# A change to a kernel

A Trainium2 kernel in raw Bass. Each change is traced through the code before it is run; then its result is given, and at the end why.

## The inputs

From the reference program:

~~~python
D_MODEL = 1024
BATCH = 1
SEQ = 512
DEPTH = 1
CHUNK = 64
EPS = 1e-6
RWKV_HEAD = 64
RWKV_HEADS = 8
RWKV_WIDTH = RWKV_HEADS * RWKV_HEAD
DECAY_LORA = 64
ICLR_LORA = 64
GATE_LORA = 128
GN_EPS = 64e-5
MLSTM_HEADS = 4
MLSTM_DK = 64
MLSTM_DV = 128
MLSTM_QK = MLSTM_HEADS * MLSTM_DK
MLSTM_WIDTH = MLSTM_HEADS * MLSTM_DV
CONV_WIDTH = 4
GATE_SOFTCAP = 15.0
MIX_WIDTH = RWKV_WIDTH + MLSTM_WIDTH
RWKV_COLS = 3 * RWKV_WIDTH + DECAY_LORA + ICLR_LORA + GATE_LORA
MLSTM_COLS = 2 * MLSTM_QK + 2 * MLSTM_WIDTH + 2 * MLSTM_HEADS
IN_COLS = RWKV_COLS + MLSTM_COLS
N_GROUPS = 4
EXPERTS_PER_GROUP = 8
N_EXPERTS = N_GROUPS * EXPERTS_PER_GROUP
TOP_K = 2
D_EXPERT = 256
D_CONV = D_MODEL
CONV_WIDTH_2 = 31
SSM_EXPAND = 2
D_INNER = SSM_EXPAND * D_MODEL
HEAD_DIM = 64
N_SSM_HEADS = D_INNER // HEAD_DIM
D_STATE = 128
SSM_CONV_WIDTH = 4
D_XBC = D_INNER + 2 * N_GROUPS * D_STATE
D_FF = ((8 * D_MODEL // 3 + 255) // 256) * 256
NORM_EPS = 1e-6
LN_EPS = 1e-5
def setup_inputs(seed=0):
    out = dict(first_inputs(seed))
    for name, value in second_inputs(seed + 1).items():
        if name != "x":
            out[name + "_2"] = value
    return out
def setup_inputs(seed=0):
    import zlib
    import numpy as np
    out = dict(_drawn_inputs(seed))
    spreads = {}
    factors = {'ada_b': 4.462,
     'mix_norm_w': 7.935,
     'rwkv_w_up': 22.04,
     'rwkv_k_k': 200.0,
     'rwkv_k_a': 4.494,
     'rwkv_gn_w': 64.0,
     'rwkv_gn_b': 200.0,
     'mlstm_conv_b': 200.0,
     'mlstm_i_b': 64.0,
     'mlstm_hn_w': 64.0,
     'ffn_norm_w': 31.816,
     'moe_b_group': 64.0,
     'moe_b_router': 64.0,
     'b_ada_mix_2': 5.571,
     'conv_dw_b_2': 8.0,
     'conv_ln_w_2': 3.976,
     'conv_ln_b_2': 35.732,
     'ssm_conv_b_2': 8.0,
     'd_skip_2': 8.0,
     'ssm_norm_w_2': 3.068,
     'b_ada_ffn_2': 4.781,
     'rwkv_w0': 8.0,
     'mlstm_conv_w': 8.0,
     'mlstm_f_b': 8.0}
    for name, (base, spread) in spreads.items():
        noise = np.random.default_rng([zlib.crc32(name.encode()), seed]).standard_normal(out[name].shape)
        drawn = base * np.exp(spread * noise) if base else spread * noise
        out[name] = __import__('jax').numpy.asarray(drawn.astype(out[name].dtype))
    for name, factor in factors.items():
        out[name] = (out[name] * factor).astype(out[name].dtype)
    return out
~~~

## The kernel

This version passes the check below. Parts that the changes do not touch are left out, as marked.

~~~python
from contextlib import ExitStack
import numpy as np
import concourse.bass as bass
from concourse import mybir
ALU = mybir.AluOpType
ACT = mybir.ActivationFunctionType
F32 = mybir.dt.float32
F32R = mybir.dt.float32r
AX = mybir.AxisListType
P = 128
T = 512
D = 1024
LN_EXP = "natural_log_exp_and_others"
KD = D // P
TT = T // P
# ... lines 16 to 18 left out
PAD = 4
TP = T + PAD
RW = 4
# ... lines 22 to 39 left out
COLUMNS = [
# ... lines 41 to 43 left out
    ("rwkv_k_k", 4), ("rwkv_k_a", 4), ("rwkv_r_k", 4), ("rwkv_gn_w", 4), ("rwkv_gn_b", 4),
# ... lines 45 to 80 left out
GOES_ON = {
# ... lines 82 to 107 left out
    "moe_w15": ("y_rwkv", 3),
# ... lines 109 to 135 left out
    "ln_square": ("gate_r", 4),
# ... lines 137 to 139 left out
    "ffn_silu": ("r_tok", 16),
# ... lines 141 to 160 left out
    "x_ffn2": ("inv", 48),
# ... lines 162 to 169 left out
    "norm_mix2_scaled": ("norm_mix_scaled", 8),
    "norm_mix2_h": ("norm_mix_h", 8),
    "norm_ffn2_square": ("norm_ffn_square", 8),
    "norm_ffn2_sum": ("norm_mix2_sum", 1),
    "norm_ffn2_std": ("norm_mix2_std", 1),
    "norm_ffn2_scaled": ("norm_mix2_scaled", 8),
    "norm_ffn2_h": ("norm_mix2_h", 8),
    "norm_out2_square": ("norm_out_square", 8),
    "norm_out2_sum": ("norm_out_sum", 1),
    "norm_out2_std": ("norm_out_std", 1),
    "norm_out2_h": ("group_exp", 1),
    "h_turned": ("r_turned", 16),
    "ranks_done": ("pairs_done", 16),
    "down_done": ("ox_done", 40),
    "combine_turned": ("xox_done", 48),
    "rows_turned": ("w_done", 4),
    "sparse_down": ("bv_done", 8),
    "y_turned": ("u_done", 8),
    "group_exp": ("prod", 40),
    "second_exp": ("gn_square", 4),
    "h_tok": ("gn_std", 5),
    "logits": ("router_gain", 2),
    "picks_ranked": ("r_ready", 16),
    "slots_done": ("ranks_done", 1),
    "group_arg": ("bv", 8),
    "second_arg": ("u", 8),
    "assigned": ("sa", 16),
    "totals": ("r_state_sum", 7),
    "combine": ("split_first", 6),
    "slots": ("ones", 1),
# ... lines 200 to 206 stand in the diff
    "x_kept": ("h_stored0", 32),
    "x_back": ("h_stored1", 32),
    "h_stored0": ("mod_landed2", 128),
    "h_stored1": ("mod_landed3", 128),
    "norm_mix2_hi": ("norm_mix_hi", 8),
    "conv_lo": ("y_state_done", 8),
    "conv_hi": ("new_state_done", 7),
    "merged_lo": ("ws_done", 8),
    "dt_hi": ("y_in_done", 8),
    "dt_lo": ("gn_mean_done", 4),
    "merged_hi": ("router_sum", 2),
    "sparse_prod": ("down_done", 0),
    "act_turned": ("combine_turned", 0),
    "sparse_y": ("y_lo", 7),
    "expert_in": ("y_hi", 9),
    "sparse_silu": ("gates_hi", 1),
    "norm_ffn_added": ("level", 48),
    "norm_ffn2_added": ("norm_ffn_added", 6),
    "norm_out2_added": ("norm_ffn2_added", 6),
    "two_heads": ("totals", 1),
    "y_picked": ("gates_lo", 1),
    "combine_stored": ("gathered0", 0),
}
class Steps:
    def __init__(self, engine, semaphore):
        self.engine, self.semaphore, self.count = engine, semaphore, 0
    def mark(self, instruction):
        instruction.then_inc(self.semaphore, 1)
        self.count += 1
    def wait(self):
        self.engine.wait_ge(self.semaphore, self.count)
def two_block_program(nc, x_d, w_d, mod_w_d, c_d, col_d, con_d, sma_d, lora_d, combine_d, h_d, y_d, x_kept_d, out_d):
    with ExitStack() as ctx:
        signals = {}
        def S(name):
            while name in GOES_ON:
                name = GOES_ON[name][0]
            if name not in signals:
                signals[name] = ctx.enter_context(nc.semaphore(name))
            return signals[name]
        def at_count(name, n):
            semaphore = S(name)
            while name in GOES_ON:
                name, before = GOES_ON[name]
                n = n + before
            return semaphore, n
# ... lines 253 to 274 left out
        bank = [ctx.enter_context(nc.psum_tensor(f"bank{b}", [P, T], F32)) for b in range(8)]
        def area(offset, *shape):
            n = int(np.prod(shape))
            assert offset + n <= AW, (offset, n)
            v = arena[:, offset:offset + n]
            if len(shape) == 2:
                v = v.rearrange("p (a b) -> p a b", a=shape[0])
            if len(shape) == 3:
                v = v.rearrange("p (a b c) -> p a b c", a=shape[0], b=shape[1])
            return v
        def column(name, i=0, rows=P):
            return col[0:rows, COL[name] + i:COL[name] + i + 1]
# ... lines 287 to 361 left out
        at = {}
# ... lines 363 to 453 left out
        def act_mlstm_gates(act, steps):
# ... lines 455 to 460 left out
            act.preload_act_table_set(LN_EXP)
            act.wait_ge(*at_count("gate_raw", 2))
            steps.mark(act.activation(m_rows(f_row), m_rows(f_row), ACT.Exp, scale=-CAP))
            steps.wait()
# ... lines 465 to 473 left out
        def act_gate_weights(act):
            act.preload_act_table_set(LN_EXP)
# ... lines 476 to 489 left out
        def act_head_squares(act):
            act.wait_ge(*at_count("m_out", TT))
            for h in range(MH):
                act.activation(m_square[:, h, :], y_mlstm[:, h, :], ACT.Square).then_inc(S("m_square"), 1)
        def act_head_gains(act, steps):
# ... lines 495 to 497 left out
            steps.wait()
# ... lines 499 to 514 left out
        def dve_gate_rows(dve, steps):
# ... lines 516 to 518 left out
            steps.wait()
            steps.mark(dve.scalar_tensor_tensor(m_rows(g_row), m_rows(g_row), CAP, m_rows(b_row), ALU.mult, ALU.add))
            steps.mark(dve.tensor_scalar(w_row[0:MH, P:T:P], b_row[0:MH, P - 1:T - P:P], -1.0, None, ALU.mult))
            steps.wait()
            steps.mark(dve.tensor_tensor_scan(m_rows(max_row), m_rows(w_row), m_rows(g_row), 0.0, ALU.add, ALU.max))
            steps.mark(dve.memset(m_small[0:MH, 4:4 + TT], 0.0))
            steps.wait()
            steps.mark(dve.tensor_tensor(m_small[0:MH, 5:4 + TT], max_row[0:MH, P - 1:T - P:P], b_row[0:MH, P - 1:T - P:P], ALU.subtract))
            steps.wait()
# ... lines 528 to 585 left out
        def dve_out(dve, steps, tt):
            dve.wait_ge(*at_count("den_abs", tt + 1))
            dve.wait_ge(*at_count("exp_m_done", tt + 1))
            dve.tensor_tensor(den_max, den_abs, bank[at[("exp_m", tt)]][:, :], ALU.max).then_inc(S("den"), 1)
            dve.wait_ge(*at_count("den", tt + 1))
            steps.mark(dve.reciprocal(den_max, den_max))
            steps.wait()
            dve.wait_ge(*at_count("num_done", tt + 1))
            dve.tensor_tensor(y_mlstm[:, :, tt * P:tt * P + P], bank[at[("num", tt)]][:, :].rearrange("p (h t) -> p h t", h=MH),
                              den_max.rearrange("p (h t) -> p h t", h=MH), ALU.mult).then_inc(S("m_out"), 1)
        def dve_heads_out(dve, steps):
            for h in range(MH):
                dve.wait_ge(*at_count("m_std", h + 1))
                steps.mark(dve.scalar_tensor_tensor(y_mlstm[:, h, :], y_mlstm[:, h, :], column("mlstm_hn_w", h), m_gain[:, h, :], ALU.mult, ALU.mult))
            steps.wait()
            for h in range(MH):
                dve.tensor_tensor(y_mlstm[:, h, :], y_mlstm[:, h, :], m_proj[:, 8 + h, PAD:TP], ALU.mult).then_inc(S("y_mlstm"), 1)
        rate = area(13416, RW, T)
        b_in = area(15464, RW, T)
        kk = area(17512, RW, T)
        gate_r = area(19560, RW, T)
        bonus = area(21608, RW, T)
        sums, cum_p = area(23656, RW, T), area(23656, RW, T)
        cum_inv = rate
        v_tok_r, kk_tok = area(13416, TT, 512), hT[:, 4:8, :]
        k_and_b = [area(23656, TT, 512), hT[:, 0:4, :]]
        k_scale = bonus
        kk_sides = [area(lo, T) for lo in (25704, 26216, 19560, 20072)]
        shift_diff = area(29408, T)
        mu_off = area(29368, R_TILES)
        V0 = 6192 + 8 * TP
        w_t = area(V0, RW, T)
        v_second = area(V0 + RW * T, 2, 512)
        u_tok = area(0, TT, 512)
        r_both = [area(25704, 2 * TT, 256), area(27752, 2 * TT, 256)]
        level_t = area(4128, 2 * TT, 256)
        gn_square, gn_rate = area(4128, RW, P), area(4640, RW, P)
        gn_gated = area(5152, RW, P)
        silu_c2 = area(12384, D)
        ab = xT
        ring_words = ring[:, :, :].rearrange("p a b -> p (a b)")
        inv2 = ring_words[:, 0:8 * 512].rearrange("p (q n) -> p q n", q=8)
        prod = ring_words[:, 8 * 512:8 * 768].rearrange("p (q n) -> p q n", q=8)
        r_state = rstd[:, 1, 0:256].rearrange("p (n i) -> p n i", n=RW)
        chunk_p = rstd[:, 0, :].rearrange("p (r c x) -> p r c x", r=4, c=8)[:, :, :, 0:1]
        y_rwkv = area(6192 + 4 * TP, RW, TP)[:, :, PAD:TP]
        def chains(k):
            first = 4 * (k // 2) + k % 2
            return first, first + 2
        def n_level(l, k, x):
            return 8 * l + 2 * k + x + 1
        def n_prod(l, k, x):
            return 8 * (l - 1) + 2 * k + x + 1
        def four(x):
            return x.rearrange("p (h t) -> p h t", h=4)
        def place(q):
            return (q + 4) % 8
        def half_rows(half):
            return slice(64 * half, 64 * half + 64)
        def v_and_sa(c):
            return v_tok_r[:, c // 2, :] if c % 2 == 0 else v_second[:, c // 2 % 2, :]
        def last_rate(half):
            return bank[at[("gn_mean" if half else "gn_var", TT - 1)]][:, half * 2 * P:half * 2 * P + 2 * P]
        W_OUT = {(0, 0): 1, ("v", 0): 2, (0, 1): 3, ("v", 1): 4, (1, 0): 5, (1, 1): 6, ("v", 2): 7, ("v", 3): 8}
        def pe_decays(pe, mm, take):
            pe.wait_ge(*at_count("r_lora", 2))
            for n in range(RW):
                out = take(("decay_up", n), ("rate", n + 1))
                mm(out[:, :], lora_up[0:64, n * P:n * P + P], r_proj[0:64, WA_TILE, PAD:TP]).then_inc(S("lora_done"), 1)
            for n in range(RW):
                out = take(("a_up", n), ("r_a", n + 1))
# ... lines 657 to 667 left out
        def pe_gates_up(pe, mm, take):
            for n in range(RW):
                out = take(("g_up", n), ("gate_r", n + 1))
                mm(out[:, :], g_up[:, n * P:n * P + P], r_proj[:, G_TILE, PAD:TP]).then_inc(S("lora_done"), 1)
        def pe_rwkv(pe, mm, flip, take, out_half):
            r_f, k_f, v_f = r_proj[:, 0:4, PAD:TP], r_proj[:, 4:8, PAD:TP], r_proj[:, 8:12, PAD:TP]
            def turn(i, src, tt):
                out = take(("r_tok", i, tt), ("r_tok", 4 * i + tt + 1))
# ... lines 676 to 698 left out
            def level_zero(k):
                for x, q in enumerate(chains(k)):
                    pe.wait_ge(*at_count("level", n_level(0, k, x)))
                out = [take(("xx", 0, q), ("inv", n_level(0, k, x))) for x, q in enumerate(chains(k))]
# ... lines 703 to 710 left out
            def values(k):
                out = [take(("bv", q), ("bv", 2 * k + x + 1)) for x, q in enumerate(chains(k))]
                pe.wait_ge(*at_count("r_tok", TT))
# ... lines 714 to 718 left out
            def left(l, k):
                for x, q in enumerate(chains(k)):
                    pe.wait_ge(*at_count("level", n_level(l, k, x)))
                    pe.wait_ge(*at_count("inv", n_level(l - 1, k, x)))
# ... lines 723 to 727 left out
            def right(l, k):
                out = [take(("xx", l, q), ("inv", n_level(l, k, x))) for x, q in enumerate(chains(k))]
# ... lines 730 to 760 left out
            for s in range(20):
                if s < 19:
                    left(1 + (s + 1) // 4, (s + 1) % 4)
                right(1 + s // 4, s % 4)
                beside(s)
            def corrected(k):
                pe.wait_ge(*at_count("bv", 2 * k + 2))
                out = [take(("u", q), ("u", 2 * k + x + 1)) for x, q in enumerate(chains(k))]
                for x in range(2):
                    pe.wait_ge(*at_count("inv", n_level(5, k, x)))
                def one(x, q, rows, half, c, i):
                    return mm(out[x][half_rows(1 - rows.start // 64), c], inv2[rows, place(q), c], ab[rows, q, 256 + i * 64:256 + i * 64 + 64])
                for x, last in crossed(k, one):
                    last.then_inc(S("u_done"), 1)
            def decayed_keys(two):
                out = [take(("w_t", two, c), ("w_t", W_OUT[two, c])) for c in range(2)]
                for a in range(2):
                    for i in range(4):
                        for par in range(2):
                            q, h = 4 * two + 2 * a + par, 2 * i + par
                            for c in range(2):
                                rows = slice(64 * c, 64 * c + 64)
                                last = mm(out[c][64 * par:64 * par + 64, a * 256 + i * 64:a * 256 + i * 64 + 64],
                                          kk_tok[rows, q // 2, h * 64:h * 64 + 64], inv2[rows, place(q), i * 64:i * 64 + 64])
                                if a == 1 and i == 3 and par == 1:
                                    last.then_inc(S("w_done"), 1)
            def group_mean(tt):
                out = take(("gn_mean", tt), ("gn_centred", tt + 1) if tt < TT - 1 else ("y_last", 4))
                pe.wait_ge(*at_count("y_raw", 2 * tt + 2))
                mm(out[:, :].rearrange("p (n t) -> p n t", n=RW), head_ones, y_rwkv[:, :, tt * P:tt * P + P]).then_inc(S("gn_mean_done"), 1)
            def group_var(tt):
# ... lines 792 to 801 stand in the diff
                other = half_rows(1 - half)
                tok = slice(c * C64, c * C64 + C64)
                pe.wait_ge(*at_count("r_state", c + 1))
                pe.wait_ge(*at_count("w_t", W_OUT[c // 4, half]))
                out = [take(("ws", c, par), ("sa", 2 * c + par + 1)) for par in range(2)]
                for n in range(RW):
                    for par in range(2):
                        r = half_rows(par)
                        last = mm(out[par][other, n * 64:n * 64 + 64], w_t[r, n, tok], r_state[r, n, :])
                last.then_inc(S("ws_done"), 1)
                y = take(("y", c), ("y_raw", c + 1))
                for n in range(RW):
                    for par in range(2):
                        r = half_rows(par)
                        last = mm(y[r, n * 64:n * 64 + 64], r_state[r, n, :], r_f[r, n, tok], n == 0, False)
                last.then_inc(S("y_state_done"), 1)
                if c == 0:
                    corrected(2)
                if c == 1:
                    decayed_keys(1)
                if c >= 2:
                    out_half(0, c - 2, None, (0,))
                pe.wait_ge(*at_count("sa", 2 * c + 2))
                pe.wait_ge(*at_count("y_state_done", c + 1))
                if c < 7:
                    new = take(("new_state", c), ("r_state_sum", c + 1))
                    for n in range(RW):
                        for par in range(2):
                            h = 2 * n + par
                            last = mm(new[half_rows(par), n * 64:n * 64 + 64], k_and_b[half][:, tt, h * 64:h * 64 + 64], v_and_sa(c)[:, h * 64:h * 64 + 64])
                    last.then_inc(S("new_state_done"), 1)
# ... lines 833 to 855 left out
        def act_decays(act):
            act.wait_ge(*at_count("shifted", 6))
            act.wait_ge(*at_count("qk_done", TT))
            for n in range(RW):
                act.activation(kk_sides[n], x_in(4 + n), ACT.Square, scale=column("rwkv_k_k", n)).then_inc(S("kk_square"), 1)
# ... lines 861 to 866 left out
            act.preload_act_table_set(LN_EXP)
        def act_key_gains(act, steps):
# ... lines 869 to 874 left out
            steps.wait()
# ... lines 876 to 886 left out
        def act_gates_up(act):
            act.wait_ge(*at_count("kk_unit", RW))
            for n in range(RW):
                act.wait_ge(*at_count("lora_done", 2 * RW + n + 1))
                act.activation(gate_r[:, n, :], bank[at[("g_up", n)]][:, :], ACT.Copy).then_inc(S("gate_r"), 1)
        def act_rwkv(act, steps, upper_out):
            act.wait_ge(*at_count("r_ready", 3 * RW))
            def turned(i, tt):
                act.wait_ge(*at_count("r_turned", 4 * i + tt + 1))
                turn = bank[at[("r_tok", i, tt)]]
                if i < 2:
                    act.activation((v_tok_r, kk_tok)[i][:, tt, :], turn[:, :], ACT.Copy).then_inc(S("r_tok"), 1)
                    return
                for half in range(2):
                    into = k_and_b[half][half_rows(1 - half if i == 2 else half), tt, :]
                    last = act.activation(into, turn[half_rows(half), :], ACT.Copy)
                last.then_inc(S("r_tok"), 1)
            def product(l, k):
                for x, q in enumerate(chains(k)):
                    act.wait_ge(*at_count("ox_done", n_prod(l, k, x)))
                    if l > 1:
                        act.wait_ge(*at_count("xox_done", n_level(l - 1, k, x)))
                    act.activation(prod[:, q, :], bank[at[("ox", l, q)]][:, 0:256], ACT.Copy).then_inc(S("prod"), 1)
            for tt in range(TT):
                turned(0, tt)
            act.wait_ge(*at_count("c_2_landed", 16))
            act.activation(silu_c2, silu_c2, ACT.Silu).then_inc(S("silu_c"), 1)
            for k in range(4):
                for x, q in enumerate(chains(k)):
                    act.wait_ge(*at_count("bv_done", 2 * k + x + 1))
                    act.activation(ab[:, q, 256:512], bank[at[("bv", q)]][:, 0:256], ACT.Copy).then_inc(S("bv"), 1)
            product(1, 0)
# ... lines 919 to 924 stand in the diff
                    act.activation(bonus[:, n, :], bonus[:, n, :], ACT.Identity, bias=column("rwkv_gn_b", n)).then_inc(S("bonus_b"), 1)
                if s >= 8:
                    turned((s - 8) // 4 + 1, s % 4)
                if s >= 16:
                    act.wait_ge(*at_count("y_mlstm", s - 15))
                    act.activation(y_hi_r[:, RW + s - 16, :], y_mlstm[:, s - 16, :], ACT.Copy).then_inc(S("y_hi"), 1)
            def corrected(k):
                for x, q in enumerate(chains(k)):
                    act.wait_ge(*at_count("u_done", 2 * k + x + 1))
                    act.activation(u_tok[:, q // 2, :].rearrange("p (n two d) -> p n two d", n=4, two=2)[:, :, q % 2, :],
                                   four(bank[at[("u", q)]][:, 0:256]), ACT.Copy).then_inc(S("u"), 1)
            def decayed_keys(two, c):
                act.wait_ge(*at_count("w_done", 2 * two + c + 1))
                into = w_t[:, :, two * 256:two * 256 + 256].rearrange("p n (a c t) -> p n a c t", a=2, c=2)[:, :, :, c, :]
                act.activation(into, bank[at[("w_t", two, c)]][:, :].rearrange("p (a n t) -> p n a t", a=2, n=4), ACT.Copy).then_inc(S("w_t"), 1)
            def second_values(tt):
                act.activation(v_second[64:128, tt % 2, :], v_tok_r[64:128, tt, :], ACT.Copy).then_inc(S("w_t"), 1)
            def square(tt):
# ... lines 943 to 949 stand in the diff
                    act.wait_ge(*at_count("gn_scaled", tt))
                r = gn_rate[:, :, :].rearrange("p n t -> p (n t)")
                steps.mark(act.activation(r, bank[at[("gn_var", tt)]][:, :], ACT.Ln, bias=column("eps_gn"), scale=1 / 64))
                steps.wait()
                act.activation(r, r, ACT.Exp, scale=-0.5).then_inc(S("gn_std"), 1)
# ... lines 955 to 966 stand in the diff
            for c in range(2 * TT):
                if c == 0:
                    corrected(2)
                if c == 1:
                    decayed_keys(1, 0)
                    decayed_keys(1, 1)
                act.wait_ge(*at_count("y_in_done", c + 1))
                act.activation(y_rwkv[:, :, c * C64:c * C64 + C64], four(bank[at[("y", c)]][:, 0:256]), ACT.Copy).then_inc(S("y_raw"), 1)
                if c == 0:
                    corrected(3)
                if c < 2:
                    upper_out(c)
                if c == 1:
                    second_values(2)
                if c == 3:
                    second_values(3)
                if c == 4:
                    upper_out(2)
                if c == 6:
# ... lines 986 to 995 stand in the diff
            act.wait_ge(*at_count("gn_scaled", TT - 1))
            r = gn_rate[:, :, :].rearrange("p n t -> p (n t)")
# ... lines 998 to 1003 stand in the diff
                act.activation(y_hi_r[:, 2 * half:2 * half + 2, (TT - 1) * P:], last_rate(half).rearrange("p (n t) -> p n t", n=2), ACT.Copy).then_inc(S("y_hi"), 1)
            upper(TT - 2)
            upper_out(5)
        def dve_shift(dve, i):
            t = R_ORDER[i]
            dve.wait_ge(*at_count("r_proj", i + 1))
            if i:
                dve.wait_ge(*at_count("shifted", i))
            else:
                dve.wait_ge(*at_count("pads", 2))
            if i >= R_PLAIN:
                later = x_in(t, 1, T - 1)
                dve.scalar_tensor_tensor(later, bank[at[("r", t)]][:, 0:T - 1], column("rwkv_mu", t), later, ALU.mult, ALU.add).then_inc(S("shifted"), 1)
                return
            dve.tensor_tensor(shift_diff, x_in(t, -1), x_in(t), ALU.subtract).then_inc(S("shift_diff"), 1)
            dve.wait_ge(*at_count("shift_diff", i + 1))
            dve.scalar_tensor_tensor(x_in(t), shift_diff, column("rwkv_mu", t), x_in(t), ALU.mult, ALU.add).then_inc(S("shifted"), 1)
        def dve_sums(dve):
            for n in range(RW):
                dve.wait_ge(*at_count("rate", n + 1))
                dve.tensor_tensor_scan(sums[:, n, :], constant("reset64", 0, T), rate[:, n, :], 0.0, ALU.mult, ALU.add).then_inc(S("rate_sums"), 1)
        def dve_key_scales(dve, steps):
            steps.mark(dve.tensor_scalar(gain[:, 0:4], col[:, COL["rwkv_k_a"]:COL["rwkv_k_a"] + 4], -1.0, 1.0, ALU.mult, ALU.add))
            steps.wait()
            for n in range(RW):
                dve.wait_ge(*at_count("r_a", n + 1))
                steps.mark(dve.tensor_scalar(k_scale[:, n, :], b_in[:, n, :], column("rwkv_k_a", n), gain[:, n:n + 1], ALU.mult, ALU.add))
            steps.wait()
        def dve_keys(dve, steps):
            for n in range(RW):
# ... lines 1034 to 1040 left out
            steps.wait()
# ... lines 1042 to 1055 left out
        def dve_rwkv(dve, steps, modulate, mod_bias, half_add):
# ... lines 1057 to 1068 left out
                masked("ab", q, [ab[:, q, :]], "strict64")
            steps.mark(dve.tensor_copy(chunk_p, cum_p[:, :, C64 - 1:T:C64]))
            dve.memset(r_state[:, :, :], 0.0).then_inc(S("r_state"), 1)
            steps.wait()
            eye = constant("eye64", 0, 64).rearrange("p (a t) -> p a t", a=1).broadcast_to([P, 8, 64])
            for k in range(4):
                for x, q in enumerate(chains(k)):
                    dve.wait_ge(*at_count("xox_done", n_level(0, k, x)))
                    dve.tensor_tensor(inv2[:, place(q), :].rearrange("p (h t) -> p h t", h=8), eye,
                                      bank[at[("xx", 0, q)]][:, :].rearrange("p (h t) -> p h t", h=8), ALU.subtract).then_inc(S("inv"), 1)
                modulate(MOD_LATE + k, MOD_LATE + k + 1)
            for s in range(20):
                l, k = 1 + s // 4, s % 4
                n = 256 if l == 5 else 512
                for x, q in enumerate(chains(k)):
                    dve.wait_ge(*at_count("xox_done", n_level(l, k, x)))
                    dve.wait_ge(*at_count("inv", n_level(l - 1, k, x)))
                    dve.tensor_tensor(inv2[:, place(q), 0:n], inv2[:, place(q), 0:n], bank[at[("xx", l, q)]][:, 0:n], ALU.subtract).then_inc(S("inv"), 1)
                if s in (0, 2, 4, 6):
                    for q in (s, s + 1):
                        masked("rp", q, [r[:, q, :] for r in r_both], "causal64")
                done = [MOD_LATE + 4 + min(20, x + sum(x > y for y in (9, 11, 13, 15))) for x in (s, s + 1)]
                modulate(*done)
            mod_bias(MOD_LATE, MOD_OUT)
            def scaled(tt):
                dve.wait_ge(*at_count("gn_std", tt + 1))
                for n in range(RW):
                    y = y_rwkv[:, n, tt * P:tt * P + P]
                    last = dve.scalar_tensor_tensor(y, y, column("rwkv_gn_w", n), gn_rate[:, n, :], ALU.mult, ALU.mult)
                last.then_inc(S("gn_scaled"), 1)
# ... lines 1099 to 1109 stand in the diff
                dve.wait_ge(*at_count("ws_done", c + 1))
                for par in range(2):
                    by_par = lambda x: x.rearrange("p (n two d) -> p n two d", n=4, two=2)[:, :, par, :]
                    dve.scalar_tensor_tensor(by_par(v_and_sa(c)[other, :]), four(bank[at[("ws", c, par)]][other, 0:256]), -1.0, by_par(u_tok[other, tt, :]),
                                             ALU.mult, ALU.subtract).then_inc(S("sa"), 1)
                if c < 7:
                    dve.wait_ge(*at_count("new_state_done", c + 1))
                    dve.wait_ge(*at_count("r_state", c + 1))
                    dve.tensor_tensor(flat, flat, bank[at[("new_state", c)]][:, 0:256], ALU.add).then_inc(S("r_state_sum"), 1)
                    dve.wait_ge(*at_count("r_state_sum", c + 1))
                    dve.tensor_tensor(r_state[:, :, :], r_state[:, :, :], chunk_p[:, :, c, :].broadcast_to([P, RW, 64]), ALU.mult).then_inc(S("r_state"), 1)
                if c == 1:
# ... lines 1122 to 1142 stand in the diff
                steps.mark(dve.tensor_tensor(last_rate(half), last_rate(half), two, ALU.mult))
            steps.wait()
            for half in range(2):
                by_n = last_rate(half).rearrange("p (n t) -> p n t", n=2)
                dve.tensor_tensor(by_n, by_n, bonus[:, 2 * half:2 * half + 2, tt * P:tt * P + P], ALU.add).then_inc(S("y_last"), 1)
            for half in range(2):
                by_n = last_rate(half).rearrange("p (n t) -> p n t", n=2)
                dve.wait_ge(*at_count("y_hi", MH + TT + half))
                dve.tensor_tensor(y_rwkv_r[:, 2 * half:2 * half + 2, tt * P:tt * P + P], by_n, y_hi_r[:, 2 * half:2 * half + 2, tt * P:tt * P + P].bitcast(F32), ALU.subtract).then_inc(S("y_last"), 1)
        def pool_rwkv(pool, steps, lower_out):
            for l in range(6):
                for k in range(4):
                    for x, q in enumerate(chains(k)):
                        if l == 0:
                            pool.wait_ge(*at_count("pairs", q + 1))
                        elif l == 1:
                            pool.wait_ge(*at_count("xox_done", n_level(0, k, x)))
                        else:
                            pool.wait_ge(*at_count("ox_done", n_prod(l - 1, k, x)))
                        pool.tensor_tensor(four(level_t[:, q, :]), four(ab[:, q, 0:256]),
                                           constant("levels", l, 64).rearrange("p (a t) -> p a t", a=1).broadcast_to([P, 4, 64]), ALU.mult).then_inc(S("level"), 1)
                    if l == 1:
                        pool.wait_ge(*at_count("bonus_out", k + 1))
                        pool.tensor_tensor(bonus[:, k, :], bonus[:, k, :], x_in(8 + k), ALU.mult).then_inc(S("bonus"), 1)
            for n in range(MH):
                pool.wait_ge(*at_count("y_hi", n + 1))
                pool.tensor_tensor(y_mlstm_r[:, n, :], y_mlstm[:, n, :], y_hi_r[:, RW + n, :].bitcast(F32), ALU.subtract).then_inc(S("y_lo"), 1)
            pool.wait_ge(*at_count("bonus_b", RW))
            pool.wait_ge(*at_count("gate_r", RW))
            lower_out(0)
# ... lines 1173 to 1186 stand in the diff
        expert_silu = area(4096, 2, 2, T)
        expert_act = expert_silu
        expert_w = area(6144, 2, T)
        logits = area(7168, TT, 36)
        one_group, masked_e = area(7376, TT, NG), area(7440, TT * NG * EG)
        chosen = area(7576, TT, EG)
        ranked = area(7616, TT, EG)
        first, second = area(7656, TT, EG), area(7696, TT, EG)
        tiny = area(10820, 12 * TT)
        combine = area(7796, TT, NE)
        combine_t = area(7936, T)
        exp_g = area(8456, TT, NG)
        rows_in = area(0, 2, D)
        rows_t = area(2048, 2, KD * P)
        sparse_silu, sparse_prod, sparse_act = area(4096, 2 * P), area(4352, 2 * P), area(4608, 2 * P)
        y_rows = area(4864, 2, D)
        h_tok = area(0, TT, D)
        router_gw = area(5200, KD, 36)
        y_pick = area(0, 2 * TT, D)
        pick2 = area(8976, 2 * TT, NE)
        pick = [pick2[:, 0:TT, :], pick2[:, TT:2 * TT, :]]
        assigned = area(9232, TT, NE)
        slot_value = area(9360, 2, 2 * TT, NE)
        totals = area(9872, NE)
        rank_of = area(9904, 2 * TT)
        flag_f = area(9920, 1)
        ranked_pick = area(10000, 2, TT * NE)
        picked, rank = area(10000, TT, NE), area(10128, TT, NE)
        slot_of = area(10300, 2 * TT, CAP_E)
        more_ring = area(11368, MORE, UNIT)
# ... lines 1217 to 1364 left out
        def first_uppers(act):
            act.preload_act_table_set(LN_EXP)
# ... lines 1367 to 1369 left out
        def dve_moe(dve, steps):
# ... lines 1371 to 1378 left out
            steps.wait()
# ... lines 1380 to 1383 left out
            def step(ins):
                steps.mark(ins)
                steps.wait()
# ... lines 1387 to 1404 left out
            steps.wait()
# ... lines 1406 to 1499 left out
        def pe_sparse(pe, mm, flip, weights):
# ... lines 1501 to 1525 left out
            def down(p):
                w = [weights(p, 8 + i) for i in range(4)]
                pe.wait_ge(*at_count("sparse_act", p + 1))
                for half in range(2):
                    if p:
                        pe.wait_ge(*at_count("sparse_y", p * 2 + (half - 1)))
                    for i in range(4):
                        f, e = divmod(i, 2)
                        last = mm(bank[4 + half][CAP_E * e:CAP_E * e + CAP_E, :], sparse_act[:, f * P + CAP_E * e:f * P + CAP_E * e + CAP_E],
# ... lines 1535 to 1557 left out
        def act_sparse(act):
# ... lines 1559 to 1569 left out
            def act_out(p):
                act.wait_ge(*at_count("act_turned", p + 1))
                act.activation(sparse_act, bank[3][:, 0:2 * P], ACT.Copy).then_inc(S("sparse_act"), 1)
# ... lines 1573 to 1882 left out
        def act_mix2(act, steps):
# ... lines 1884 to 1919 left out
            def squares(g):
                for j in range(4):
                    act.wait_ge(*at_count("y_gated", 4 * g + j + 1))
                    act.activation(xbc_of[g % 2][:, j, :], y_ssm[:, 4 * g + j, :], ACT.Square).then_inc(S("group_square"), 1)
# ... lines 1924 to 1928 left out
            def gain_out(g):
                act.wait_ge(*at_count("group_mean", g + 1))
                steps.mark(act.activation(group_gain, group_gain, ACT.Ln))
                steps.wait()
# ... lines 1933 to 1970 left out
            steps.wait()
            steps.mark(act.activation(row_tmp[0:NE, :], row_tmp[0:NE, :], ACT.Exp, scale=-1.0))
            steps.wait()
# ... lines 1974 to 1991 left out
            for g in range(NG - 1):
# ... lines 1993 to 2008 left out
                if g:
                    act.preload_act_table_set(LN_EXP)
# ... lines 2011 to 2032 left out
            for k in range(KD):
                act.wait_ge(*at_count("ln_centred", k + 1))
                act.activation(ln_square[:, k, :], conv_y[:, k, :], ACT.Square).then_inc(S("ln_square"), 1)
# ... lines 2036 to 2039 left out
            act.preload_act_table_set(LN_EXP)
# ... lines 2041 to 2053 left out
            act.preload_act_table_set(LN_EXP)
# ... lines 2055 to 2083 left out
            act.preload_act_table_set(LN_EXP)
            merged_upper(KD - 1)
        def dve_mix2(dve, steps, modulate, mod_bias):
# ... lines 2087 to 2108 left out
            def ssm_conv(g, two):
                for tap in range(3):
                    for r in (2 * two, 2 * two + 1):
# ... lines 2112 to 2117 left out
                if two < 2:
                    turn_lower(TURN_UNITS[2 * g + two])
# ... lines 2120 to 2141 left out
            def state_out(g, tt):
                if tt:
# ... lines 2144 to 2146 left out
                    steps.wait()
# ... lines 2148 to 2192 left out
            steps.wait()
            steps.mark(dve.tensor_scalar(row_tmp[0:NE, :], row_dt[0:NE, :], a_pos[0:NE, :], None, ALU.mult))
            steps.wait()
            steps.mark(dve.tensor_tensor_scan(row_acs[0:NE, :], constant("reset128", 0, T, NE), row_tmp[0:NE, :], 0.0, ALU.mult, ALU.add))
            steps.wait()
# ... lines 2198 to 2214 left out
            for two in range(3):
                ssm_conv(0, two)
            dve.wait_ge(*at_count("ssm_cols", 2))
            for g in range(NG - 1):
# ... lines 2219 to 2248 left out
                for two in range(3):
                    ssm_conv(g + 1, two)
# ... lines 2251 to 2355 left out
        def act_ffn2(act, steps):
            def upper(n):
                act.wait_ge(*at_count("ffn_act", n + 1))
                act.activation(ffn_hi_r[:, n, :], ffn_act[:, n, :], ACT.Copy).then_inc(S("ffn_hi"), 1)
            for n in range(F_TILES):
# ... lines 2361 to 2364 left out
                if n:
                    upper(n - 1)
            act.preload_act_table_set(LN_EXP)
            upper(F_TILES - 1)
# ... lines 2369 to 2401 left out
        def act_square(act, name, k):
            act.activation(hT[:, k, :], xT[:, k, :], ACT.Square).then_inc(S(name + "_square"), 1)
# ... lines 2404 to 2408 left out
        def act_std(act, steps, name, eps="eps_norm", into=1):
            act.wait_ge(*at_count(name + "_sum", 1))
            steps.mark(act.activation(rstd[:, into, :], bank[at[(name, "sum")]][:, :], ACT.Ln, bias=column(eps), scale=1 / D))
            steps.wait()
# ... lines 2413 to 2417 left out
        def dve_norm(dve, steps, name, weight, scale, weight_2=None, between=None):
            if scale is not None:
                steps.mark(dve.scalar_tensor_tensor(gain[:, :], mod[:, scale:scale + KD], 1.0,
                                                    col[:, COL[weight]:COL[weight] + KD], ALU.add, ALU.mult))
                steps.wait()
            if weight_2 is not None:
                steps.mark(dve.tensor_tensor(gain[:, :], gain[:, :], col[:, COL[weight_2]:COL[weight_2] + KD], ALU.mult))
                steps.wait()
# ... lines 2426 to 2474 left out
        def pool_split(pool, first, count, before, homes=2):
# ... lines 2476 to 2881 left out
        def _(act):
# ... lines 2883 to 2885 left out
            act.preload_act_table_set(LN_EXP)
# ... lines 2887 to 2955 left out
            steps.wait()
            act.activation(token_rstd, token_rstd, ACT.Exp, scale=-0.5).then_inc(S("norm_ffn_std"), 1)
            act_moe(act, steps)
            for k in range(KD):
                act.wait_ge(*at_count("x_moe", k + 1))
                act.activation(x_square[:, k, :], xT[:, k, :], ACT.Square).then_inc(S("norm_out_square"), 1)
# ... lines 2962 to 2977 left out
            for half, t in enumerate(HALVES):
                act.wait_ge(*at_count("x_ffn2", KD + half))
                act.activation(hT[:, KD - 1, t], xT[:, KD - 1, t], ACT.Square).then_inc(S("norm_out2_square"), 1)
                act.wait_ge(*at_count("norm_out2_sum", half + 1))
                steps.mark(act.activation(rstd[:, 1, t], bank[at[("norm_out2", "sum", half)]][:, t], ACT.Ln, bias=column("eps_norm"), scale=1 / D))
                steps.wait()
                act.activation(rstd[:, 1, t], rstd[:, 1, t], ACT.Exp, scale=-0.5).then_inc(S("norm_out2_std"), 1)
        @block.vector
        def _(dve):
# ... lines 2987 to 3006 left out
            def early_gain(k):
# ... lines 3008 to 3011 left out
                steps.wait()
# ... lines 3013 to 3020 left out
            for k in range(KD):
                steps.wait()
# ... lines 3023 to 3067 left out
            def half_add(part, n):
                if part == 0 and n == 0:
                    dve.wait_ge(*at_count("mod", 2))
                    dve.wait_ge(*at_count("x_landed", 32))
                if part == 0 and n == 4:
                    dve.wait_ge(*at_count("x_landed", 48))
                if n % 2 == 0:
                    dve.wait_ge(*at_count("w_half", 4 * part + n // 2 + 1))
                else:
                    dve.wait_ge(*at_count("unit_done", at[("unit", "w_out", part, n)]))
                if part:
                    dve.wait_ge(*at_count("x_half", n + 1))
                dve.scalar_tensor_tensor(xT[:, n, :], bank[at[("w_out", part, n)]][:, :], mod[:, G_M + n:G_M + n + 1], xT[:, n, :],
                                         ALU.mult, ALU.add).then_inc(S("x_mix" if part else "x_half"), 1)
            dve_rwkv(dve, steps, modulate, mod_bias, half_add)
            dve.wait_ge(*at_count("mod", 4))
            steps.mark(dve.scalar_tensor_tensor(gain[:, :], mod[:, SC_F:SC_F + KD], 1.0, col[:, COL["ffn_norm_w"]:COL["ffn_norm_w"] + KD], ALU.add, ALU.mult))
            steps.wait()
# ... lines 3086 to 3089 left out
            half_add(0, 6)
            half_add(0, 7)
            for n in range(KD):
                half_add(1, n)
# ... lines 3094 to 3103 left out
        def _(pool):
# ... lines 3105 to 3108 left out
            def lower_out(j):
                u = OUT_FIRST + j
                pool.wait_ge(*at_count("split_hi", u + 1))
                pool.tensor_tensor(ring_r[:, u % RING, :], ring[:, u % RING, :], hi_unit(u).bitcast(F32), ALU.subtract).then_inc(S("split"), 1)
            pool_rwkv(pool, Steps(pool, S("pool_step")), lower_out)
            for j in range(KD // 2 + 1, KD):
                lower_out(j)
# ... lines 3116 to 3262 left out
~~~

## The check

Each version is built for the chip and then run in the instruction-level simulator with its race detector on. The run must end, and the outputs must be finite and agree with the reference within bounds. A version can fail by a data race, a semaphore race, a deadlock, NaN or inf, wrong values, a read of memory that it has not written, or a refusal by the build. The simulator fills memory that was never written with NaN and refuses most reads of bytes that still belong to an earlier tile.

## Change 1, to the kernel above

~~~diff
--- before.py
+++ after.py
@@ -200,7 +200,8 @@
     "router_gain": ("w_t", 8),
     "router_sum": ("gn_var_done", 4),
     "moe_up": ("y_raw", 8),
-    "sparse_act": ("gn_centred", 4),
+    "gn_gated": ("gn_centred", 4),
+    "sparse_act": ("gn_gated", 4),
     "norm_ffn2_hi": ("norm_mix2_hi", 8),
     "ffn_hi": ("ssm_hi", 16),
     "ffn_lo": ("ssm_lo", 16),
@@ -792,10 +793,13 @@
                 out = take(("gn_var", tt), ("gn_std", tt + 1) if tt < TT - 1 else ("y_last", 4))
                 pe.wait_ge(*at_count("gn_square", tt + 1))
                 mm(out[:, :], head_ones, gn_square[:, :, :].rearrange("p n t -> p (n t)")).then_inc(S("gn_var_done"), 1)
+            pe.wait_ge(*at_count("r_tok", 2 * TT))
+            for k in range(2):
+                for x in range(2):
+                    pe.wait_ge(*at_count("inv", n_level(5, k, x)))
+            decayed_keys(0)
             corrected(0)
             corrected(1)
-            pe.wait_ge(*at_count("r_tok", 2 * TT))
-            decayed_keys(0)
             pe.wait_ge(*at_count("r_tok", 4 * TT))
             for c in range(2 * TT):
                 tt, half = divmod(c, 2)
@@ -919,6 +923,8 @@
             for s in range(20):
                 if s < 19:
                     product(1 + (s + 1) // 4, (s + 1) % 4)
+                if s == 4:
+                    act.preload_act_table_set(LN_EXP)
                 if 8 <= s < 16 and s % 2:
                     n = (s - 8) // 2
                     act.wait_ge(*at_count("bonus", n + 1))
@@ -943,7 +949,8 @@
                 act.wait_ge(*at_count("gn_centred", tt + 1))
                 if tt:
                     act.wait_ge(*at_count("gn_var_done", tt))
-                act.activation(gn_square[:, :, :], y_rwkv[:, :, tt * P:tt * P + P], ACT.Square).then_inc(S("gn_square"), 1)
+                y = y_rwkv[:, :, tt * P:tt * P + P] if tt < TT - 1 else bank[at[("gn_mean", tt)]][:, :].rearrange("p (n t) -> p n t", n=RW)
+                act.activation(gn_square[:, :, :], y, ACT.Square).then_inc(S("gn_square"), 1)
             def rate_out(tt):
                 act.wait_ge(*at_count("gn_var_done", tt + 1))
                 if tt:
@@ -955,12 +962,11 @@
             def upper(tt):
                 act.wait_ge(*at_count("y_rwkv", tt + 1))
                 act.activation(y_hi_r[:, 0:RW, tt * P:tt * P + P], y_rwkv[:, :, tt * P:tt * P + P], ACT.Copy).then_inc(S("y_hi"), 1)
-            act.preload_act_table_set(LN_EXP)
             act.wait_ge(*at_count("mod_used", MOD_OUT))
+            decayed_keys(0, 0)
             corrected(0)
             corrected(1)
             act.wait_ge(*at_count("r_tok", 4 * TT))
-            decayed_keys(0, 0)
             second_values(0)
             decayed_keys(0, 1)
             second_values(1)
@@ -986,10 +992,10 @@
                     upper_out(3)
                 if c >= 2 and c % 2 == 0:
                     square(c // 2 - 1)
+                if c >= 5 and c % 2:
+                    upper(c // 2 - 2)
                 if c >= 3 and c % 2:
                     rate_out(c // 2 - 1)
-                if c >= 5 and c % 2:
-                    upper(c // 2 - 2)
             square(TT - 1)
             upper_out(4)
             act.wait_ge(*at_count("gn_var_done", TT))
@@ -998,6 +1004,8 @@
             steps.mark(act.activation(r, bank[at[("gn_var", TT - 1)]][:, :], ACT.Ln, bias=column("eps_gn"), scale=1 / 64))
             steps.wait()
             for half in range(2):
+                if half:
+                    act.wait_ge(*at_count("gn_gated", RW))
                 act.activation(last_rate(half), r[:, half * 2 * P:half * 2 * P + 2 * P], ACT.Exp, scale=-0.5).then_inc(S("gn_std"), 1)
             for half in range(2):
                 act.wait_ge(*at_count("y_last", half + 1))
@@ -1099,11 +1107,14 @@
             def centred(tt):
                 dve.wait_ge(*at_count("gn_mean_done", tt + 1))
                 y = y_rwkv[:, :, tt * P:tt * P + P]
-                dve.scalar_tensor_tensor(y, bank[at[("gn_mean", tt)]][:, :].rearrange("p (n t) -> p n t", n=RW), -1 / 64, y, ALU.mult, ALU.add).then_inc(S("gn_centred"), 1)
+                mean = bank[at[("gn_mean", tt)]][:, :].rearrange("p (n t) -> p n t", n=RW)
+                dve.scalar_tensor_tensor(y if tt < TT - 1 else mean, mean, -1 / 64, y, ALU.mult, ALU.add).then_inc(S("gn_centred"), 1)
             flat = r_state[:, :, :].rearrange("p n i -> p (n i)")
             for c in range(2 * TT):
                 tt, half = divmod(c, 2)
                 other = half_rows(1 - half)
+                if c >= 3:
+                    half_add(0, c - 3)
                 if half == 0:
                     dve.wait_ge(*at_count("u", 4 if tt < 2 else 8))
                     dve.wait_ge(*at_count("w_t", W_OUT["v", tt]))
@@ -1122,21 +1133,19 @@
                     dve.wait_ge(*at_count("bonus_b", RW))
                     dve.wait_ge(*at_count("gate_r", RW))
                     steps.mark(dve.tensor_tensor(bonus[:, :, 3 * P:4 * P], bonus[:, :, 3 * P:4 * P], gate_r[:, :, 3 * P:4 * P], ALU.mult))
-                if c >= 3:
-                    half_add(0, c - 3)
                 if c >= 4 and half == 0:
                     scaled(tt - 2)
                 if c >= 2 and half == 0:
                     centred(tt - 1)
             tt = TT - 1
-            y = y_rwkv[:, :, tt * P:tt * P + P]
+            y = bank[at[("gn_mean", tt)]][:, :].rearrange("p (n t) -> p n t", n=RW)
             centred(tt)
             scaled(tt - 1)
             dve.wait_ge(*at_count("gn_centred", TT))
             for n in range(RW):
-                steps.mark(dve.scalar_tensor_tensor(gn_gated[:, n, :], y[:, n, :], column("rwkv_gn_w", n), gate_r[:, n, tt * P:tt * P + P], ALU.mult, ALU.mult))
+                dve.scalar_tensor_tensor(gn_gated[:, n, :], y[:, n, :], column("rwkv_gn_w", n), gate_r[:, n, tt * P:tt * P + P], ALU.mult, ALU.mult).then_inc(S("gn_gated"), 1)
             half_add(0, 5)
-            steps.wait()
+            dve.wait_ge(*at_count("gn_gated", RW))
             for half in range(2):
                 dve.wait_ge(*at_count("gn_std", TT + half))
                 two = gn_gated[:, 2 * half:2 * half + 2, :].rearrange("p n t -> p (n t)")
@@ -1173,14 +1182,11 @@
             lower_out(1)
             for tt in range(TT - 1):
                 y = y_rwkv[:, :, tt * P:tt * P + P]
-                if tt == 1:
-                    lower_out(2)
                 pool.wait_ge(*at_count("gn_scaled", tt + 1))
                 steps.mark(pool.tensor_tensor(y, y, bonus[:, :, tt * P:tt * P + P], ALU.add))
                 steps.wait()
                 pool.tensor_tensor(y, y, gate_r[:, :, tt * P:tt * P + P], ALU.mult).then_inc(S("y_rwkv"), 1)
-                if tt:
-                    lower_out(2 + tt)
+                lower_out(2 + tt)
                 pool.wait_ge(*at_count("y_hi", MH + tt + 1 if tt < TT - 2 else MH + TT + 1))
                 pool.tensor_tensor(y_rwkv_r[:, :, tt * P:tt * P + P], y, y_hi_r[:, 0:RW, tt * P:tt * P + P].bitcast(F32), ALU.subtract).then_inc(S("y_lo"), 1)
         moe_sum = area(0, KD, T)
~~~

### Trace

1. Hunks in order.
- GOES_ON: new name `gn_gated` at ("gn_centred", 4); `sparse_act` now follows ("gn_gated", 4).
- PE: `decayed_keys(0)` moves ahead of `corrected(0/1)`, with explicit `inv` waits; banks from `take` change order.
- ACT: table preload moves to s == 4.
- ACT `square`: for tt = 3 it reads bank `gn_mean,3`.
- ACT: old preload removed; `decayed_keys(0, 0)` moves before `corrected(0)` and before the `r_tok` 16 wait.
- ACT: `upper` goes before `rate_out`.
- ACT: half 1 of the last Exp waits on `gn_gated` 4.
- DVE `centred(3)` writes into the `gn_mean,3` bank; `half_add(0, c-3)` moves to the top of trip c.
- DVE tail: `gn_gated` is computed from the bank and increments `gn_gated`.
- POOL: `lower_out(2+tt)` after each tt.

2. Counts. `gn_centred` gets 4 increments and `gn_gated` 4 more, so ("gn_gated", 4) is value 8 and `sparse_act` begins at 8. DVE waits for `gn_centred` 4 before it issues the `gn_gated` instructions. A wait of 4 therefore cannot be met by a later increment. The arithmetic agrees.

3. The `gn_mean,3` bank, access by access.
- PE `group_mean(3)` writes it and increments `gn_mean_done` to 4.
- DVE `centred(3)` waits on that, reads `mean` from PSUM and `y` from SBUF, and writes `mean` in fp32. That is one PSUM tensor input and a 4-byte write, which is legal.
- ACT `square(3)`: `act.wait_ge(*at_count("gn_centred", tt + 1))`, value 4, then `act.activation(gn_square[:, :, :], y, ACT.Square)` reads all 512 columns on 128 partitions.
- DVE: `scaled(tt - 1)`, `dve.wait_ge(*at_count("gn_centred", TT))`, then four `scalar_tensor_tensor(gn_gated[:, n, :], y[:, n, :], ...)` that read the same bank.

4. Is ACT's Square of tt = 3 ordered against those four DVE reads? DVE's waits in that stretch are `gn_mean_done` 4, `gn_std` 3 (inside `scaled(2)`) and `gn_centred` 4. `gn_std` 3 comes from `rate_out(2)` at c = 7, which stands before `square(3)` on ACT, so it says nothing of the Square. No DVE wait on `gn_square` 4 is present. ACT's waits before `square(3)` are `gn_centred` 4 and `gn_var_done` 3, neither of which follows the `gn_gated` reads. Both engines are released by the same value 4. Before the change both read `y_rwkv` in SBUF, where two readers do no harm. The Trainium skill, "PSUM — Partial Sum Buffer", states that any two engines on one bank and quadrant at once raise a collision, a ScalarE read with a VectorE read included, and that colliding readers get wrong data. The two reads are unordered on every schedule.

5. ACT's write of `last_rate(1)`, columns 256 to 511 of the same bank. It now waits on `gn_gated` 4, so DVE's reads are complete. The Square is complete too, because ACT waited on `gn_var_done` 4, which follows `gn_square` 4. `last_rate(0)` is in the `gn_var,3` bank, behind the Ln and `steps.wait()`. This write is closed.

6. PE order. `decayed_keys(0)` reads `inv2` for q = 0..3. `chains(0)` = (0, 2) and `chains(1)` = (1, 3); the waits are `inv` 41, 42, 43, 44, covering all four. `kk_tok` needs `r_tok` 8, which is awaited. The banks ("w_t",0,0) and ("w_t",0,1) are freed by `w_t` 1 and 3; the ("u", q) banks by `u` 1 to 4. ACT order is decayed(0,0), corrected(0), corrected(1), `r_tok` 16, second_values(0), decayed(0,1), second_values(1). The `w_t` increments are still numbered 1, 2, 3, 4 as in `W_OUT`. The six banks taken in a row fit inside eight, so corrected(1) need not wait for `w_t` 3 if `take` rotates. The body of `take` is left out.

7. ACT `decayed_keys(0, 0)` now precedes `r_tok` 16. It writes `w_t` at V0 = 6192 + 8·516 = 10320, words 10320 to 12367. If `r_proj` starts at 6192, as `y_rwkv` suggests, this is tiles 8 to 11, the v values. Their readers are the PE turn of i = 0, done by `r_tok` 4, and POOL's `x_in(8 + k)` product, covered by the `bonus` waits at s = 9, 11, 13, 15 on ACT. The turns of i = 2, 3 write `k_and_b` at 23656 and `hT`, not this area. `silu_c2` starts at 12384, beyond `w_t`. The source tiles of turns 2 and 3 are in lines left out. Nothing printed breaks here.

8. Preload at s == 4. The Silu stands before the loop. After it come Copy, Identity and Square until Ln in `rate_out`, so the set is loaded in time for Ln and Exp. What DVE's `modulate` needs from ACT is not affected by a table load.

9. `upper` before `rate_out`. At c = 5, `upper(0)` waits on `y_rwkv` 1, which needs `gn_scaled` 1 from DVE at c = 4, which needs `gn_std` 1 from c = 3. At c = 7, `upper(1)` needs `scaled(1)` at DVE c = 6, which needs `rate_out(1)` at c = 5. No cycle appears, and the `y_hi` numbering 5, 6 is unchanged.

10. `half_add(0, c-3)` at the top of trip c, ahead of the `sa` writes. PE issues the `(0,)` part of `out_half(0, c-2)` at trip c ≥ 2 before its `sa` 2c+2 wait. At DVE c = 3, unit 0 was issued at PE c = 2. At c = 7, unit 4 was issued at PE c = 6. Each unit is one trip early, so DVE does not wait on its own `sa`. `half_add` writes `xT[:, n, :]`, which is `ab[:, n]`. At c = 3, n = 0, `ab` q = 0 was last read by `corrected(0)`, long complete. The write of n = 4 is at c = 7, after `u` 8 was awaited at c = 4. The body of `out_half` is left out.

11. POOL `lower_out(2)` now comes at tt = 0, after `y_rwkv` 1 and before the `y_hi` 5 wait. It needs `split_hi` from `upper_out(2)` at ACT c = 4, which precedes `upper(0)`. `lower_out(3)` at tt = 1 and `lower_out(4)` at tt = 2 stand where they did. `lower_out(3)` follows `y_rwkv` 2, so `upper(1)` is not held by it.

12. `y_rwkv` for tt = 3 stays uncentred. POOL handles only tt < 3, and the tail writes `y_rwkv_r` from `by_n`, so no printed reader needs the centred SBUF copy. The values stay the same.

13. Weighing. Counts, reorderings and operands close in steps 2 and 5 to 12, apart from unseen helper bodies. The fault of step 4 is structural: ScalarE's Square and VectorE's four `gn_gated` instructions read the `gn_mean,3` bank with no semaphore between them. The new `gn_gated` wait guards only the later Exp write. The forecast is a PSUM bank conflict reported as a data race.

Verdict before the run: it fails with a data race (chance of passing: 20 in 100).

### Result

The version failed with a data race.

~~~text
PsumBankConflict: PSUM bank conflict (core 0): Activation READ(bank5) and the earlier DVE READ(bank5) both use PSUM bank 5, partitions 0-31, and nothing orders them: the earlier instruction is DVE instruction #391 and engine Activation is only synchronized with DVE instructions through #383.
Prior Instruction I-15044 : DVE TensorScalarPtr out=[dt.float32@arena_set+5536:[[29920, 128], [1, 128]]] in=[dt.float32@bank5_set+384:[[512, 128], [1, 128]], dt.float32@col_set+181:[[646, 128], [1, 1]], dt.float32@arena_set+21480:[[29920, 128], [1, 128]]] op0=AluOpType.mult reverse0=False op1=AluOpType.mult reverse1=False apply_transpose=False is_tensor_scalar_addr=False is_scalar_tensor_tensor=True is_tensor_tensor_scan=False negate_second_output=False  update:S[gn_centred]++1
Current Instruction I-12891 : ACT Activation wait:S[gn_var_done]>=3 out=[dt.float32@arena_set+4128:[[29920, 128], [1, 512]]] in=[dt.float32@bank5_set:[[512, 128], [1, 512]], 0, 1, 0] func=ActivationFunctionType.Square  update:S[gn_square]++1
~~~

## Trying a fix

Step 4 found it. The DVE read at bank5+384 writing arena 5536 is the n = 3 `gn_gated` instruction (5152 + 384), #391; ACT's is `square(3)`, ordered only through `centred(3)`, #383. DVE must wait for `gn_square` 4 before its four reads.

~~~diff
--- before.py
+++ after.py
@@ -1143,4 +1143,5 @@
             scaled(tt - 1)
             dve.wait_ge(*at_count("gn_centred", TT))
+            dve.wait_ge(*at_count("gn_square", TT))
             for n in range(RW):
                 dve.scalar_tensor_tensor(gn_gated[:, n, :], y[:, n, :], column("rwkv_gn_w", n), gate_r[:, n, tt * P:tt * P + P], ALU.mult, ALU.mult).then_inc(S("gn_gated"), 1)
~~~

The wait orders all four DVE reads after ACT's Square. It closes no cycle: `square(3)` needs `gn_centred` 4, already issued by DVE, and `gn_var_done` 3, which `scaled(2)` already implied through `gn_std` 3. No count moves, and `second_exp` still starts after `gn_square` 4. The later Exp write stays behind `gn_gated` 4. The remaining risk is a second fault in the tail or in the left-out helpers, which the early stop hid. Chance of passing: 88 in 100.

The patched version passed the check.

The run confirms that the wait on `gn_square` 4 cures the conflict and uncovers no second one in the simulator; the patched version was not run on a chip. It gives up the overlap of the Square with the four `gn_gated` products, and all of the change's lines stay. "DVE must wait" is too strong: `square(3)` could wait on `gn_gated` 4 instead. The change's reorderings passed together, none alone.

## Why change 1 failed

The rule that decides the case comes from the Trainium skill, "PSUM — Partial Sum Buffer": two engines must not access one bank and quadrant at once, even when both only read. Before the change the same two readers were just as unordered, but they read `y_rwkv` in SBUF, which protected them.

By that page a chip is harmed too whenever the reads overlap in time, with status 1004 and wrong data; this was not run on a chip.

The trace in hindsight. Step 4 decided it, and it holds. The recounts hold too: `inv` 41 to 44, V0 = 10320, `gn_gated` 4 at value 8. Steps 6 and 10 rested on the left-out bodies of `take` and `out_half`, and step 11 on that of `upper_out`. Step 7 rested on a guess at where `r_proj` starts and on left-out turn sources. The patched version keeps the reorderings of steps 6 to 11 and the wait of step 5, and its pass settles those doubts for the simulator only. The trace named no second fault, and the run showed none.

To carry over. When a change moves a value from SBUF into a PSUM bank, list every access to that bank by TensorE, ScalarE and VectorE, and for each pair on different engines that shares a quadrant find an order by semaphores. Two readers released by the same count are unordered unless another wait orders them, and in one bank and quadrant two reads at the same time collide.
